# A change to a kernel

A Trainium2 kernel in raw Bass. Each change is traced through the code before it is run; then its result is given, and at the end why.

## The inputs

From the reference program:

~~~python
D_MODEL = 1024
BATCH = 1
SEQ = 256
DEPTH = 2
HEAD_DIM = 64
MLA_HEADS = 8
MLA_Q_RANK = 256
MLA_KV_RANK = 128
MLA_NOPE = 64
MLA_ROPE = 32
MLA_V = 64
DSA_HEADS = 4
IDX_HEADS = 8
IDX_DIM = 32
DSA_TOPK_MAX = 256
DIL_CONFIGS = ((128, 1), (512, 4), (2048, 16))
DIL_HEADS = 4
MIX_WIDTH = (MLA_HEADS + DSA_HEADS + DIL_HEADS) * HEAD_DIM
ROPE_THETA = 500000.0
ROT_HEAD_DIMS = HEAD_DIM // 4
ROT_IDX_DIMS = IDX_DIM // 4
Q_BLOCK = 128
N_GROUPS = 4
EXPERTS_PER_GROUP = 8
TOP_K_IN_GROUP = 2
EXPERT_HIDDEN = 256
DEEPNORM_ALPHA = (2.0 * DEPTH) ** 0.25
DEEPNORM_BETA = (8.0 * DEPTH) ** -0.25
LN_EPS = 1e-5
RMS_EPS = 1e-6
NEG_INF = -1e30
IN_SPLITS = (MLA_Q_RANK, MLA_KV_RANK, MLA_ROPE,
             DSA_HEADS * HEAD_DIM, HEAD_DIM, HEAD_DIM,
             IDX_HEADS * IDX_DIM, IDX_DIM, IDX_HEADS,
             3 * len(DIL_CONFIGS) * DIL_HEADS * HEAD_DIM)
IN_COLS = sum(IN_SPLITS)
GRID_W = 64
CTX_LEN = 256
N_MIXERS = 3
D_FF = 4 * D_MODEL
GLA_HEADS = 4
def setup_inputs(seed=0):
    out = dict(first_inputs(seed))
    for name, value in second_inputs(seed + 1).items():
        if name != "x":
            out[name + "_2"] = value
    return out
def setup_inputs(seed=0):
    import zlib
    import numpy as np
    out = dict(_drawn_inputs(seed))
    spreads = {}
    factors = {'mla_q_norm': 8.0,
     'mla_kv_norm': 8.0,
     'router_group_b': 8.0,
     'router_expert_b': 7.84,
     'gla_b_a2_2': 5.053,
     'gla_norm_2': 23.309,
     'ssd_conv_b_2': 8.0,
     'ssd_d_2': 8.0,
     'ssd_norm_2': 27.277}
    for name, (base, spread) in spreads.items():
        noise = np.random.default_rng([zlib.crc32(name.encode()), seed]).standard_normal(out[name].shape)
        drawn = base * np.exp(spread * noise) if base else spread * noise
        out[name] = __import__('jax').numpy.asarray(drawn.astype(out[name].dtype))
    for name, factor in factors.items():
        out[name] = (out[name] * factor).astype(out[name].dtype)
    return out
~~~

## The kernel

This version passes the check below. Parts that the changes do not touch are left out, as marked.

~~~python
import math
from contextlib import ExitStack
import numpy as np
import concourse.bass as bass
from concourse import mybir
F32 = mybir.dt.float32
F32R = mybir.dt.float32r
I32 = mybir.dt.int32
ALU = mybir.AluOpType
ACT = mybir.ActivationFunctionType
AX = mybir.AxisListType.X
P = 128
D = 1024
KT = D // P
# ... lines 15 to 26 left out
DIL_COLS = 12 * HD
CHUNK = 512
N_IN = -(-IN_COLS // CHUNK)
QH = NOPE + ROPE
GROUPS, EXP_PER, NEXP, EH = 4, 8, 32, 256
# ... lines 32 to 37 stand in the diff
NFREQ = HALF_M + HALF_H + HALF_I
def host_constants():
    out = {}
    out["ident"] = np.eye(P, dtype=np.float32)
    perm = np.zeros((P, P), np.float32)
# ... lines 43 to 47 left out
    for t in range(TT):
# ... lines 49 to 51 left out
        for n, ok in enumerate(kinds):
# ... lines 53 to 55 left out
    for half in (HALF_M, HALF_H, HALF_I):
# ... lines 57 to 64 left out
    route[:, MC_E32:MC_E32 + NEXP] = 32 * np.arange(NEXP)
    route[:, MC_OVR:MC_OVR + NEXP] = NEXP * 32 - 32 - 32 * np.arange(NEXP)
# ... lines 67 to 72 left out
def bc(ap, axis, n):
    v = ap.unsqueeze(axis)
    shape = list(v.shape)
    shape[axis] = n
    return v.broadcast_to(shape)
class Ring:
# ... lines 79 to 82 left out
    def plan(self, key, bank):
        self.at[key] = (bank, self.uses[bank])
        self.uses[bank] += 1
    def bank(self, key):
        return self.at[key][0]
    def claim(self, eng, key, l=0, step=0):
        b, i = self.at[key]
        eng.wait_ge(self.empty[b], l * self.uses[b] + (i + 1) + step)
    def filled(self, eng, key, l=0, step=0):
        b, i = self.at[key]
        eng.wait_ge(self.full[b], l * self.uses[b] + (i + 2) + step)
    def read(self, eng, key, l=0, step=0):
        b, i = self.at[key]
        eng.wait_ge(self.empty[b], l * self.uses[b] + (i + 2) + step)
    def fill_done(self, ins, key):
        ins.then_inc(self.full[self.at[key][0]], 1)
    def read_done(self, ins, key):
        ins.then_inc(self.empty[self.at[key][0]], 1)
def plan_block1(full, empty):
# ... lines 102 to 122 left out
    for n, k in enumerate(keys):
        r.plan(k, n % 8)
    r.plan(("rank",), 7)
    for c in range(4):
        r.plan(("ga", 0, c), 4 + c)
# ... lines 128 to 144 stand in the diff
        place = [ctx]
        def sb(name, shape, dt=F32):
            return place[0].enter_context(nc.sbuf_tensor(name, shape, dt))
        def sem(name):
            return ctx.enter_context(nc.semaphore(name))
        ident, tab = c["ident"], c["tab"]
        bank = c["banks"]
# ... lines 152 to 165 left out
        RC = sb("RC", [P, MC_COLS])
        OVI = sb("OVI", [1, 32], I32)
        ABIAS = sb("ABIAS", [P, 12, P])
        place[0] = ExitStack()
        WD = sb("WD", [P, 2, KT, CHUNK])
# ... lines 171 to 189 left out
        XH = sb("XH", [P, TT, KT, P], F32R)
        XL = sb("XL", [P, TT, KT, P], F32R)
        XG = [sb(f"XG{s}", [P, KT, PAIR]) for s in range(2)]
        WA = [sb(f"WA{h}", [P, 4, 2, 4, EH]) for h in range(2)]
# ... lines 194 to 200 stand in the diff
        SLOT = sb("SLOT", [P, 2, TT])
        SLOTP = sb("SLOTP", [P, PAIRS, 2 * TT])
        IDF = sb("IDF", [1, 32])
        SELT = sb("SELT", [P, TT, PAIR])
        IDC = SELT[0:1].rearrange("p t n -> p (t n)").rearrange("p (j e) -> p j e", j=16)
        SELG = sb("SELG", [P, TT, PAIR], F32R)
# ... lines 207 to 216 stand in the diff
        w_in = [sem(f"a_dense_landed{s}") for s in range(2)]
        pieces = ("first", "second", "down")
        landed = [sem(f"a_{k}_weights_landed") for k in pieces]
        used = [sem(f"a_{k}_weights_used") for k in pieces]
# ... lines 221 to 241 left out
        ids_rdy = sem("a_overflow_ids")
        selg_rdy = sem("a_gather_selector")
        silu_rdy = sem("a_silu")
        swt_rdy = sem("a_scatter_selector")
# ... lines 246 to 252 left out
        def piece(what, part, first, g0, g1):
            if what == 2:
                return down_w[bass.ds(first, g1 - g0)].rearrange("e p k n -> p e k n"), WC[:, g0:g1]
            src = (gate_w, up_w)[part][bass.ds(first, g1 - g0), :, 4 * what:4 * what + 4, :]
            return src.rearrange("e p k f -> p e k f"), WA[what][:, g0:g1, part]
# ... lines 258 to 263 left out
        def chunk_src(l, n, half):
# ... lines 265 to 275 left out
            if n < ADA0 + 12:
                n0 = (n - ADA0) * CHUNK
                src = io["ada_w_2"].rearrange("l (k p) n -> l p k n", p=P)[bass.ds(l, 1), :, 4 * half:4 * half + 4, n0:n0 + CHUNK]
                return one(src), WD[:, n % 2, 4 * half:4 * half + 4, :]
            n0 = (n - MIX0) * CHUNK
            src = io["w_o"].rearrange("l (k p) n -> l p k n", p=P)[bass.ds(l, 1), :, 4 * half:4 * half + 4, n0:n0 + CHUNK]
# ... lines 282 to 284 left out
        def _(sp):
            for s in full + empty + used + [xs_free, xg_free]:
                sp.sem_inc(s, 1)
            sp.sem_inc(start, 1)
            sp.dma_start(MASK[:], io["masks"]).then_inc(mask_in, 16)
            sp.dma_start(RC[:], io["route"]).then_inc(mask_in, 16)
            with sp.Fori(0, DEPTH, 1) as l:
                for n in range(NCH):
                    if n >= 2:
                        r.filled(sp, last_use[n - 2], l)
                    else:
                        sp.wait_ge((xs_free, xg_free)[n], l + 1)
                    for half in range(2):
# ... lines 298 to 322 stand in the diff
            pool.wait_ge(abias_zero, 1)
            with pool.Fori(0, DEPTH, 1) as l:
                lay = bass.ds(l, 1)
                pool.wait_ge(x_ready, 2 * TT * l + TT)
                pool.nop(nofuse=True)
# ... lines 328 to 341 left out
                for n, name in enumerate(("ln1_g", "ln1_b")):
                    pool.dma_start(LN[:, n, :].unsqueeze(1), io[name][lay, :].partition_broadcast(P)).then_inc(ln_in, 16)
                pool.wait_ge(arow, l + 1)
                pool.nop(nofuse=True)
# ... lines 346 to 349 left out
                pool.nop(nofuse=True)
# ... lines 351 to 363 left out
        def _(pe):
            pe.wait_ge(start, 1)
            def turn(l, key, blocks, step=P):
                r.claim(pe, key, l)
                pe.nop(nofuse=True)
                for j, src in enumerate(blocks):
                    m = src.shape[1]
                    last = nc.tensor.transpose(bank[r.bank(key)][0:m, j * P:(j + 1) * P], src, ident[:])
                r.fill_done(last, key)
# ... lines 373 to 386 left out
            def values(g, h, k):
                if g < 2:
                    return VM[:, k, (4 * g + h) * HD:(4 * g + h + 1) * HD]
                if g < 5:
                    c0 = C_DIL + 2 * DIL_COLS + ((g - 2) * 4 + h) * HD
                    return U[:, k, c0:c0 + HD]
                return U[:, k, C_BV:C_BV + HD]
# ... lines 394 to 406 left out
            def scores(l, u):
# ... lines 408 to 415 left out
                per = 4 if t == 0 else 2
# ... lines 417 to 433 left out
            def outputs(l, u):
                g, t = divmod(u, 2)
                key = ("o", u)
                for j in range(t + 1):
                    r.read(pe, ("pT", u, j), l)
                r.claim(pe, key, l)
                for h in range(4):
                    for k in range(t + 1):
                        last = nc.tensor.matmul(bank[r.bank(key)][:, h * HD:(h + 1) * HD],
                                                PT[:, u % 2, h, k * P:(k + 1) * P], values(g, h, k),
                                                start=(k == 0), stop=(k == t))
                r.fill_done(last, key)
            def ada_chunk(l, u):
# ... lines 447 to 449 left out
                r.claim(pe, key, l)
# ... lines 451 to 454 left out
                r.fill_done(last, key)
            def ranks(l):
# ... lines 457 to 459 left out
                r.claim(pe, key, l)
                before, ones = RC[:, MC_LT:MC_LT + P], RC[:, MC_ONE:MC_ONE + P]
                nc.tensor.matmul(out[:, 0:NEXP], before, MS[:, 0, :], start=True, stop=True)
                nc.tensor.matmul(out[:, NEXP:2 * NEXP], before, MS[:, 1, :], start=True, stop=False)
                nc.tensor.matmul(out[:, NEXP:2 * NEXP], ones, MS[:, 0, :], start=False, stop=True)
                for t in range(TT):
# ... lines 466 to 472 stand in the diff
                    for k in (2 * half, 2 * half + 1):
                        for t in range(TT):
                            for part, x in enumerate((XH, XL)):
                                last = nc.tensor.matmul(bank[r.bank(key)][:, (k % 2) * PAIR:(k % 2 + 1) * PAIR],
# ... lines 477 to 506 stand in the diff
                    key = ("row", n)
                    pe.wait_ge(diag_rdy, 2 * l + n + 1)
                    r.claim(pe, key, l)
                    for s in range(2):
                        for t in range(TT):
                            c0 = (2 * s + t) * P
# ... lines 513 to 521 stand in the diff
                    key = ("d", i, n)
                    r.claim(pe, key, l)
                    for f in range(2):
                        for g in range(4):
                            last = nc.tensor.matmul(bank[r.bank(key)][32 * g:32 * g + 32, :],
                                                    HS[:, f * P + 32 * g:f * P + 32 * g + 32],
                                                    WC[:, g, f, n * CHUNK:(n + 1) * CHUNK], start=(f == 0), stop=(f == 1))
# ... lines 529 to 535 stand in the diff
                    for n in range(2):
                        key = ("y", t, n)
# ... lines 538 to 545 stand in the diff
                    pe.wait_ge(x_ready, 2 * TT * l + t + 1)
                    for h in range(2):
                        turn(l, ("xT", t, h), [X[:, t, (4 * h + j) * P:(4 * h + j + 1) * P] for j in range(4)])
                for t in range(TT):
                    for h in range(2):
                        r.read(pe, ("xT", t, h), l)
                for n in range(N_IN):
                    pe.wait_ge(w_in[n % 2], l * 16 * NCH + 32 * (n // 2) + 32)
                    w = min(CHUNK, IN_COLS - n * CHUNK)
# ... lines 555 to 558 left out
                for t in range(TT):
                    turn(l, ("cT", t), [CQN[:, t, j * P:(j + 1) * P] for j in range(3)])
# ... lines 561 to 582 left out
                for t in range(TT):
                    n = (t + 1) * P
                    per = 4 if t == 0 else 2
# ... lines 586 to 594 left out
                for u in range(12):
# ... lines 596 to 601 left out
                    outputs(l, u)
                pe.wait_ge(o_ready, l + 1)
                for t in range(TT):
                    for h in range(2):
                        turn(l, ("oT", t, h), [O[:, t, (4 * h + j) * P:(4 * h + j + 1) * P] for j in range(4)])
# ... lines 607 to 609 left out
                for n in range(2):
                    m = MIX0 + n
                    pe.wait_ge(w_in[m % 2], l * 16 * NCH + 32 * (m // 2) + 32)
                    for t in range(TT):
                        dense(l, ("mix", n, t), [XT[:, k, t * P:(t + 1) * P] for k in range(KT)],
                              [WD[:, m % 2, k, :] for k in range(KT)], CHUNK)
                for t in range(TT):
                    pe.wait_ge(x_ready, 2 * TT * l + TT + t + 1)
                    for h in range(2):
                        turn(l, ("x2T", t, h), [X[:, t, (4 * h + j) * P:(4 * h + j + 1) * P] for j in range(4)])
# ... lines 620 to 622 left out
                pe.wait_ge(consts_in, (l + 1) * 16 * 9)
                for t in range(TT):
                    dense(l, ("rout", t), [XT[:, k, t * P:(t + 1) * P] for k in range(KT)],
                          [RW[:, k, :] for k in range(KT)], NROUT)
# ... lines 627 to 642 stand in the diff
            def copy(l, key, dst, src, func=ACT.Copy):
                r.filled(act, key, l)
                r.read_done(nc.scalar.activation(dst, src, func), key)
            def copy_turns(l, name, dst):
                for t in range(TT):
                    for h in range(2):
                        key = (name, t, h)
                        copy(l, key, dst[:, 4 * h:4 * h + 4, t * P:(t + 1) * P],
                             bank[r.bank(key)][:, :].rearrange("p (k n) -> p k n", k=4))
            def group_copies(l, g):
                dd = QH if g < 2 else HD
                for what, dst in (("qT", QT), ("kT", KTt)):
                    for t in range(TT):
# ... lines 656 to 660 left out
                        if what == "kT" and g == 5:
                            copy(l, key, dst[0:dd, g % 2, 0, :], bank[r.bank(key)][0:dd, 0:SEQ])
                        else:
                            copy(l, key, dst[0:dd, g % 2, :, t * P:(t + 1) * P],
# ... lines 665 to 671 stand in the diff
                    w = min(CHUNK, IN_COLS - n * CHUNK)
                    for t in range(TT):
                        key = ("u", n, t)
                        copy(l, key, U[:, t, n * CHUNK:n * CHUNK + w], bank[r.bank(key)][:, 0:w])
                act.wait_ge(sq_in, 3 * l + 1)
                nc.scalar.activation(ST[:, 4:8], ST[:, 0:4], ACT.Sqrt).then_inc(sq_out, 1)
                for t in range(TT):
                    key = ("cT", t)
                    copy(l, key, CQT[:, :, t * P:(t + 1) * P], bank[r.bank(key)][:, 0:384].rearrange("p (k n) -> p k n", k=3))
                for n in range(2):
                    for t in range(TT):
                        key = ("q", n, t)
                        copy(l, key, QM[:, t, n * 384:(n + 1) * 384], bank[r.bank(key)][:, 0:384])
                for n in range(2):
                    for t in range(TT):
# ... lines 687 to 690 left out
                        r.read_done(nc.scalar.activation(
                            VM[:, t, 256 * n:256 * n + 256].rearrange("p (h d) -> p h d", h=4), b[:, :, NOPE:], ACT.Copy), key)
                for t in range(TT):
                    for h in range(2):
                        key = ("qiT", t, h)
                        copy(l, key, QIT[:, 4 * h:4 * h + 4, t * P:(t + 1) * P],
                             bank[r.bank(key)][0:IDX_D, :].rearrange("p (h n) -> p h n", h=4))
                copy(l, ("kiT",), KIT[:], bank[r.bank(("kiT",))][0:IDX_D, 0:SEQ])
                for t in range(TT):
                    n = (t + 1) * P
                    per = 4 if t == 0 else 2
# ... lines 702 to 708 left out
                for u in range(12):
# ... lines 710 to 720 left out
                    if t == 0:
                        key = ("pT", u, 0)
                        copy(l, key, PT[:, 0, :, 0:P], bank[r.bank(key)][:, :].rearrange("p (h n) -> p h n", h=4))
                    else:
                        for j in range(2):
                            key = ("pT", u, j)
                            copy(l, key, PT[:, 1, 2 * j:2 * j + 2, :], bank[r.bank(key)][:, :].rearrange("p (h n) -> p h n", h=2))
# ... lines 728 to 740 left out
                for half in (0, 2):
                    gathered(l, 0, half)
                for n, rdy in enumerate((slot_rdy, wsel_rdy)):
                    act.wait_ge(rdy, l + 1)
                    for s in range(2):
                        for t in range(TT):
# ... lines 747 to 765 stand in the diff
        def _(v):
            v.wait_ge(start, 1)
            v.wait_ge(mask_in, 32)
            TMP = [PR[:, 0, :, :].rearrange("p h n -> p (h n)"), PR[:, 1, :, :].rearrange("p h n -> p (h n)")]
            def rope(src, heads, half, f0):
# ... lines 771 to 773 left out
                cos = bc(tab[:, 0, :, f0:f0 + half], 2, heads)
                sin = bc(tab[:, 1, :, f0:f0 + half], 2, heads)
                x1, x2 = src[:, :, :, 0:half], src[:, :, :, half:2 * half]
                v.nop(nofuse=True)
# ... lines 778 to 806 left out
            def soften(l, u):
                g, t = divmod(u, 2)
                n = (t + 1) * P
                per = 4 if t == 0 else 2
# ... lines 811 to 825 left out
            def take_out(l, u):
# ... lines 827 to 830 left out
                if 2 <= g < 5:
                    return r.read_done(nc.vector.tensor_copy(OG[:, t, g - 2, :], src), key)
# ... lines 833 to 836 left out
                r.read_done(nc.vector.tensor_tensor(
                    O[:, t, c0:c0 + 256].rearrange("p (h d) -> p h d", h=4), src.rearrange("p (h d) -> p h d", h=4),
                    bc(ST[:, 24:28], 2, HD), ALU.mult), key)
            def first_max(dst, src, n, at):
                mx = ST[:, 28:30]
                nc.vector.tensor_reduce(mx, src, AX, ALU.max)
                v.drain()
                nc.vector.tensor_tensor(dst, src, bc(mx, 2, n), ALU.is_equal)
                v.drain()
                nc.vector.tensor_tensor(dst, dst, bc(c["ramp"][:, 0:n], 1, TT), ALU.mult)
                v.drain()
                nc.vector.tensor_reduce(ST[:, 30:32], dst, AX, ALU.max)
                v.drain()
                nc.vector.tensor_tensor(dst, dst, bc(ST[:, 30:32], 2, n), ALU.is_equal)
                v.drain()
# ... lines 852 to 858 stand in the diff
                for t in range(TT):
                    nc.vector.tensor_scalar(SELT[:, t, :], iota, SLOTP[:, j, t:t + 1], None, ALU.is_equal)
                v.drain()
                for t in range(TT):
                    last = nc.vector.scalar_tensor_tensor(SELG[:, t, :], iota, SLOTP[:, j, TT + t:TT + t + 1], SELT[:, t, :],
                                                          ALU.is_equal, ALU.add)
                last.then_inc(selg_rdy, 1)
            def scatter_selector(l, i):
                pq = RC[:, MC_PQ + i:MC_PQ + i + 1]
                for s in range(2):
                    nc.vector.scalar_tensor_tensor(SWT[:, s, :], ROW[:, s, :], pq, ROW[:, 2 + s, :], ALU.is_equal, ALU.mult)
                v.drain()
                nc.vector.tensor_tensor(SWT[:, 0, :], SWT[:, 0, :], SWT[:, 1, :], ALU.add).then_inc(swt_rdy, 1)
            def slots(l):
                key = ("rank",)
# ... lines 874 to 883 stand in the diff
                nc.vector.tensor_tensor(OV[:, 2, :], OV[:, 1, :], OV[:, 0, :], ALU.subtract)
                v.drain()
                nc.vector.scalar_tensor_tensor(OV[:, 3, :], OV[:, 2, :], 32.0, RC[:, MC_OVR:MC_OVR + NEXP], ALU.mult, ALU.add)
                v.drain()
                r.read_done(nc.vector.scalar_tensor_tensor(RS[:, 1], rank, 32.0, bc(OV[:, 3, :], 1, TT), ALU.is_ge, ALU.mult), key)
# ... lines 889 to 891 left out
                nc.vector.tensor_tensor(RSEL[:], M12[:], bc(RS[:, 0], 1, 2), ALU.mult)
                v.drain()
                nc.vector.tensor_reduce(SLOT[:], RSEL[:], AX, ALU.add).then_inc(slot_rdy, 1)
                v.drain()
                nc.vector.tensor_tensor(SLOTP[:], bc(SLOT[:].rearrange("p s t -> p (s t)"), 1, PAIRS),
                                        bc(RC[:, MC_PAIR:MC_PAIR + PAIRS], 2, 2 * TT), ALU.subtract)
                v.drain()
            def overflow_ids(l):
                j16 = RC[0:1, MC_J:MC_J + 16]
                v.drain()
                nc.vector.tensor_tensor(IDC, bc(OV[0:1, 1, :], 1, 16), bc(j16, 2, NEXP), ALU.is_le)
                nc.vector.tensor_scalar(IDF[:, 16:32], j16, OV[0:1, 1, NEXP - 1:NEXP], None, ALU.is_lt)
                v.drain()
                nc.vector.tensor_reduce(IDF[:, 0:16], IDC, AX, ALU.add)
                v.drain()
                nc.vector.tensor_scalar(IDF[:, 0:16], IDF[:, 0:16], NEXP - 1.0, None, ALU.min)
                v.drain()
                nc.vector.tensor_copy(OVI[:], IDF[:]).then_inc(ids_rdy, 1)
            v.drain().then_inc(x_ready, TT)
            nc.vector.memset(ABIAS[:], 0.0).then_inc(abias_zero, 1)
            with v.Fori(0, DEPTH, 1) as l:
# ... lines 913 to 946 left out
                for t in range(TT):
                    n = (t + 1) * P
                    m0 = 0 if t == 0 else P
                    per = 4 if t == 0 else 2
# ... lines 951 to 1022 left out
                nc.vector.tensor_tensor(RT[:, 1, :, 0:GROUPS], lg, bc(ST[:, 28:30], 2, GROUPS), ALU.subtract).then_inc(rexp_in, 1)
# ... lines 1024 to 1028 left out
                nc.vector.tensor_reduce(les, RT[:, 3, :, 0:NEXP].rearrange("p t (g e) -> p t e g", g=GROUPS), AX, ALU.add)
# ... lines 1030 to 1038 left out
                v.nop(nofuse=True)
                for s, hot in enumerate((hot1, hot2)):
                    nc.vector.tensor_tensor(M12[:, s].rearrange("p t (g e) -> p t g e", g=GROUPS),
                                            bc(ghot, 3, EXP_PER), bc(hot, 2, GROUPS), ALU.mult)
# ... lines 1043 to 1045 left out
                nc.vector.tensor_reduce(ST[:, 32:34], RT[:, 1, :, 0:GROUPS], AX, ALU.add)
# ... lines 1047 to 1050 left out
                nc.vector.reciprocal(ST[:, 36:38], ST[:, 32:34])
                v.drain()
                nc.vector.tensor_tensor(ST[:, 38:40], ST[:, 36:38], ST[:, 20:22], ALU.mult).then_inc(wsel_rdy, 1)
                slots(l)
# ... lines 1055 to 1079 stand in the diff
                        xs = X[:, t, n * CHUNK:(n + 1) * CHUNK]
                        r.filled(v, key, l)
                        r.read_done(nc.vector.scalar_tensor_tensor(xs, xs, ALPHA, bank[r.bank(key)][:, :], ALU.mult, ALU.add), key)
                layer_norm(l, 3, x_ready)
def setup(nc, io, c, X):
    ident, snake, ramp, tab = c["ident"], c["snake"], c["ramp"], c["tab"]
    with ExitStack() as ctx:
        def sb(name, shape, dt=F32):
            return ctx.enter_context(nc.sbuf_tensor(name, shape, dt))
# ... lines 1089 to 1100 left out
        def _(sp):
            sp.dma_start(posi[:].unsqueeze(2), io["positions"].rearrange("b (t p) -> p t b", p=P), allow_slow_non_contiguous=True).then_inc(loaded, 16)
            sp.dma_start(freq[:], io["freqs"].partition_broadcast(P)).then_inc(loaded, 16)
            sp.dma_start(ramp[:], io["ramp"].partition_broadcast(P)).then_inc(loaded, 16)
            sp.dma_start(ident[:], io["ident"]).then_inc(loaded, 16)
            sp.dma_start(snake[:], io["snake"]).then_inc(loaded, 16)
            sp.dma_start(X[:], io["x"][0].rearrange("(t p) n -> p t n", p=P)).then_inc(loaded, 16)
            sp.dma_start(vecs[:, :, 0], io["c_2"][0].rearrange("(k p) -> p k", p=P), allow_slow_non_contiguous=True).then_inc(loaded, 16)
            sp.dma_start(vecs[:, :, 1], io["c_ctx_2"].rearrange("(k p) -> p k", p=P), allow_slow_non_contiguous=True).then_inc(loaded, 16)
            sp.wait_ge(loaded, 128)
# ... lines 1111 to 1144 left out
def constants(nc, ctx):
    def sb(name, shape):
        return ctx.enter_context(nc.sbuf_tensor(name, shape, F32))
# ... lines 1148 to 1151 left out
SLOTS = 2
# ... lines 1153 to 1159 left out
SDI, SH, SG_, SR_, SN = 2048, 32, 8, 4, 128
# ... lines 1161 to 1166 left out
        self.src, self.width, self.last = src, width, last
# ... lines 1168 to 1281 left out
def block2(nc, io, c, XA, dram_cum, dram_ada):
    with ExitStack() as ctx:
        def sb(name, shape, dt=F32):
            return ctx.enter_context(nc.sbuf_tensor(name, shape, dt))
        def sem(name):
            return ctx.enter_context(nc.semaphore(name))
        ident, snake, bank = c["ident"], c["snake"], c["banks"]
# ... lines 1289 to 1292 left out
        W = sb("W", [P, SLOTS, KT, CHUNK])
# ... lines 1294 to 1302 left out
        with ExitStack() as mlp:
            def ml(name, shape, dt=F32R):
                return mlp.enter_context(nc.sbuf_tensor(name, shape, dt))
# ... lines 1306 to 1312 left out
        with ExitStack() as conv:
            for name, n in (("ahead_of_XHI", 14336), ("XHI", 4096), ("ahead_of_PHI", 5120), ("PHI", 3072)):
                part = conv.enter_context(nc.sbuf_tensor(name, [P, n], F32R))
# ... lines 1316 to 1327 left out
        V = carve(4096).rearrange("p (t n) -> p t n", t=4)
        G = carve(4096).rearrange("p (t n) -> p t n", t=4)
# ... lines 1330 to 1335 left out
        S = carve(512).rearrange("p (z n) -> p z n", z=2)
# ... lines 1337 to 1351 left out
        XTOK = carve(8192).rearrange("p (t n) -> p t n", t=4)
# ... lines 1353 to 1381 left out
        landed = [sem(f"b_weights_landed{s}") for s in range(SLOTS)]
# ... lines 1383 to 1435 left out
        def piece_used(eng, i, q):
# ... lines 1437 to 1442 left out
            else:
                eng.wait_ge(sum_used, silent.index((i, q)) + 1)
# ... lines 1445 to 1448 left out
        def _(sp):
            for s in full + empty:
                sp.sem_inc(s, 1)
            sp.sem_inc(start, 1)
            for n, key in enumerate(order):
                if n >= SLOTS:
                    old = order[n - SLOTS]
                    if chunks[old].last is None:
                        sp.wait_ge(part_done, partial.index(old) + 1)
                    elif isinstance(chunks[old].last, int):
                        sp.wait_ge(lo_done, chunks[old].last)
                    else:
                        r.filled(sp, chunks[old].last)
                for half in range(2):
                    if key[0] == "f2":
                        dst = rows_view(n % SLOTS)[:, 2 * half:2 * half + 2, :]
                        src = chunks[key].src[:, 2 * half:2 * half + 2, :]
                    else:
                        dst = W[:, n % SLOTS, 4 * half:4 * half + 4, 0:chunks[key].width]
                        src = chunks[key].src[:, 4 * half:4 * half + 4, :]
                    sp.dma_start(dst, src).then_inc(landed[n % SLOTS], 16)
# ... lines 1470 to 1518 left out
        def _(pe):
            pe.wait_ge(start, 1)
            def weights(key):
                n = number[key]
                pe.wait_ge(landed[n % SLOTS], 32 * (n // SLOTS + 1))
# ... lines 1524 to 1526 left out
            def turn(key, j, src):
                m = src.shape[1]
                k = src.shape[0]
                return nc.tensor.transpose(bank[r.bank(key)][0:m, j * P:j * P + k], src, ident[0:k, 0:k])
# ... lines 1531 to 1614 left out
            def part(what, n, ts):
# ... lines 1616 to 1810 left out
        def _(act):
            act.wait_ge(start, 1)
            def copy(key, dst, src, func=ACT.Copy, **kw):
                r.filled(act, key)
                r.read_done(nc.scalar.activation(dst, src, func, **kw), key)
# ... lines 1816 to 1837 left out
            def high_parts(i):
                for q, (kind, b, *rest) in enumerate(STEPS_F):
                    if q % 4 == 0:
                        n = number[(kind, i, b)]
                        act.wait_ge(landed[n % SLOTS], 32 * (n // SLOTS + 1))
# ... lines 1843 to 1870 left out
            def part(what, n, ts):
                dst, func = (V, ACT.Copy) if what == "gv" else (G, ACT.Silu)
# ... lines 1873 to 1905 left out
            def conv_high(m):
                n = number[("sc", m // 4)]
                if m % 4 == 0:
                    act.wait_ge(landed[n % SLOTS], 32 * (n // SLOTS + 1))
# ... lines 1910 to 1960 left out
            for g in range(SG_):
# ... lines 1962 to 1965 left out
                for jt in range(2):
                    act.wait_ge(seg_rdy, 2 * g + jt + 1)
                    for z in range(2):
                        i0, i1 = (jt * P, SEQ) if z == 0 else (0, (jt + 1) * P)
                        for h in range(4):
                            col = z * SH + 4 * g + h
# ... lines 1972 to 1983 left out
        def _(v):
# ... lines 1985 to 2015 left out
            def ffn(i, nt):
# ... lines 2017 to 2024 left out
                def hidden(b, j):
                    key = ("f1", i, 4 * b + j)
                    src = bank[r.bank(key)][:, 0:nt * P]
                    v.drain()
                    hf, hh = HF[:, 0:nt * P], HH[b % 2][:, j, 0:nt * P]
                    r.filled(v, key)
                    if b >= 2:
                        piece_used(v, i, STEPS_F.index(("f2", b - 2, 1, 1)))
                    nc.vector.tensor_scalar(hf, src, 0.0, None, ALU.max)
                    v.drain()
                    nc.vector.tensor_tensor(hf, hf, src, ALU.mult)
                    v.drain()
                    nc.vector.tensor_copy(hh, hf)
                    v.drain()
                    r.read_done(nc.vector.tensor_tensor(HL[b % 2][:, j, 0:nt * P], hf, hh.bitcast(F32), ALU.subtract), key)
# ... lines 2040 to 2262 left out
            nc.vector.tensor_tensor(DA[:], DT[:], bc(DROW[:, 1, :], 1, 4), ALU.mult).then_inc(da_rdy, 1)
# ... lines 2264 to 2290 left out
            def group_finish(g):
                key = ("cb", g)
                for jt in range(2):
                    v.wait_ge(seg_exp, 2 * g + jt + 1)
                    for h in range(4):
                        for z in range(2):
                            col = z * SH + 4 * g + h
# ... lines 2298 to 2301 left out
                    for h in range(4):
                        col = SH + 4 * g + h
# ... lines 2304 to 2343 left out
            Y = XTOK[:, 0:2, :]
# ... lines 2345 to 2368 left out
def hybrid_kernel(nc, io, out):
    with ExitStack() as ctx:
        c = constants(nc, ctx)
        XA = ctx.enter_context(nc.sbuf_tensor("XA", [P, 4, D], F32))
        X = XA[:, 0:TT, :]
# ... lines 2374 to 2383 left out
        def _(sp):
            sp.dma_start(out[0].rearrange("(t p) n -> p t n", p=P), X).then_inc(stored, 16)
            sp.wait_ge(stored, 16)
# ... lines 2387 to 2401 left out
~~~

## The check

Each version is built for the chip and then run in the instruction-level simulator with its race detector on. The run must end, and the outputs must be finite and agree with the reference within bounds. A version can fail by a data race, a semaphore race, a deadlock, NaN or inf, wrong values, a read of memory that it has not written, or a refusal by the build. The simulator fills memory that was never written with NaN and refuses most reads of bytes that still belong to an earlier tile. The race detector takes semaphore waits and drains, with what follows from them, as order. Queue order serves between TensorE's matmuls and transposes, except in the row-tile case below; on another engine it does not order a compute instruction's write after an earlier compute instruction's read, whatever the distance. It also counts as data races, when nothing orders them, two engines on one PSUM bank and 32-partition quadrant, reads included; two matmuls from different row tiles of one tiling mode into one bank and quadrant; and two Pool instructions in which different Q7 cores both read or both write the same 16 partitions, the cores being counted from each operand's start partition. A wait on an engine's compute instruction covers its earlier compute instructions. Most reads of SBUF or PSUM bytes last written under another tensor's name are refused, padding included.

## Change 1, to the kernel above

~~~diff
--- before.py
+++ after.py
@@ -32,6 +32,10 @@
 NROUT = GROUPS + NEXP
 QUADS, MQ, PAIR = 12, 8, 256
 PAIRS = QUADS // 2
+STEPS_E = [(0, None), (1, 8), (2, None), (3, 9), (4, None), (5, 10), (6, 11), (7, None)]
+TURN_OF = {q: n for n, q in enumerate(q for step in STEPS_E for q in step if q is not None)}
+GATHER_IN = {0: 4, 1: 1, 3: 2, 4: 5, 5: 3}
+GATHERS = [0] + list(GATHER_IN.values())
 MC_IOTA, MC_LT, MC_ONE, MC_E32, MC_OVR, MC_THR, MC_J, MC_PAIR, MC_PQ = 0, 256, 384, 512, 544, 576, 584, 600, 606
 MC_COLS = 618
 HALF_M, HALF_H, HALF_I = 16, 8, 4
@@ -128,17 +132,23 @@
     for t in range(TT):
         for n in range(2):
             r.plan(("y", t, n), 2 * t + n)
-    for i in range(QUADS):
-        r.plan(("gu", i), 4)
-        if i == 0:
+    for a, o in STEPS_E:
+        r.plan(("gu", a), 4)
+        if o is not None:
+            r.plan(("gu", o), 5)
+        if a == 0:
             for n in range(2):
                 r.plan(("row", n), 6 + n)
-        if i % 2 == 0 and i // 2 + 1 < PAIRS:
+        if a in GATHER_IN:
             for c in range(4):
-                r.plan(("ga", i // 2 + 1, c), 6 + c % 2)
-        r.plan(("hT", i), 5)
+                r.plan(("ga", GATHER_IN[a], c), 6 + c % 2)
+        r.plan(("hT", a), 6)
         for n in range(2):
-            r.plan(("d", i, n), 6 + n)
+            r.plan(("d", a, n), 6 + n)
+        if o is not None:
+            r.plan(("hT", o), 6)
+            for n in range(2):
+                r.plan(("d", o, n), 6 + n)
     return r
 def block1(nc, io, c, X, dram_ada):
     with ExitStack() as ctx:
@@ -194,7 +204,6 @@
         WC = sb("WC", [P, 4, 2, D])
         M12 = sb("M12", [P, 2, TT, NEXP])
         MS = sb("MS", [P, TT, NEXP])
-        NGT = sb("NGT", [P, NEXP, 7])
         OV = sb("OV", [P, 4, NEXP])
         RS = sb("RS", [P, 2, TT, NEXP])
         RSEL = sb("RSEL", [P, 2, TT, NEXP])
@@ -207,10 +216,11 @@
         DG = sb("DG", [P, 2, 2, TT, P])
         ROW = sb("ROW", [P, 4, SEQ])
         SG = sb("SG", [P, EH])
-        H = sb("H", [P, 2, P])
+        H = [sb(f"H{s}", [P, 2, P]) for s in range(2)]
         HS = sb("HS", [P, 2 * P])
         Y = sb("Y", [P, D])
         SWT = sb("SWT", [P, 2, SEQ])
+        NGT = SWT[:].rearrange("p s n -> p (s n)")[:, 0:7 * NEXP].rearrange("p (e m) -> p e m", m=7)
         full = [sem(f"a_full{b}") for b in range(8)]
         empty = [sem(f"a_empty{b}") for b in range(8)]
         r = plan_block1(full, empty)
@@ -298,25 +308,37 @@
                         src, dst = chunk_src(l, n, half)
                         sp.dma_start(dst, src).then_inc(w_in[n % 2], 16)
                 sp.wait_ge(o_ready, l + 1)
-                for i in range(MQ):
-                    for k in range(3):
-                        sp.wait_ge(used[k], l * QUADS + (i + 1))
-                        for part in range(2):
+                def load(q, k, ids, on):
+                    sp.wait_ge(used[k], l * QUADS + (TURN_OF[q] + 1))
+                    for part in range(1 if k == 2 and q >= MQ else 2):
+                        if q < MQ:
                             g0, g1 = (2 * part, 2 * part + 2) if k == 2 else (0, 4)
-                            src, dst = piece(k, part, l * NEXP + (4 * i + g0), g0, g1)
+                            src, dst = piece(k, part, l * NEXP + (4 * q + g0), g0, g1)
                             sp.dma_start(dst, src).then_inc(landed[k], 16)
-                sp.wait_ge(ids_rdy, l + 1)
-                sp.nop(nofuse=True)
-                for i in range(MQ, QUADS):
-                    tiles = [4 * (i - MQ) + g for g in range(4)]
-                    ids = [sp.value_load(OVI[0:1, j:j + 1], min_val=0, max_val=NEXP - 1) for j in tiles]
-                    on = [sp.value_load(OVI[0:1, 16 + j:17 + j], min_val=0, max_val=1) for j in tiles]
-                    for k in range(3):
-                        sp.wait_ge(used[k], l * QUADS + (i + 1))
-                        for g in range(4):
-                            for part in range(1 if k == 2 else 2):
+                        else:
+                            for g in range(4):
                                 src, dst = piece(k, part, l * NEXP + ids[g], g, g + 1)
                                 sp.dma_start(dst, src, cond=on[g]).then_inc(landed[k], 16)
+                for k in range(3):
+                    load(0, k, None, None)
+                for a, o in STEPS_E:
+                    ids = on = None
+                    if o is not None:
+                        if o == MQ:
+                            sp.wait_ge(ids_rdy, l + 1)
+                            sp.nop(nofuse=True)
+                        tiles = [4 * (o - MQ) + g for g in range(4)]
+                        ids = [sp.value_load(OVI[0:1, j:j + 1], min_val=0, max_val=NEXP - 1) for j in tiles]
+                        on = [sp.value_load(OVI[0:1, 16 + j:17 + j], min_val=0, max_val=1) for j in tiles]
+                    for k in range(2):
+                        if o is not None:
+                            load(o, k, ids, on)
+                        if a + 1 < MQ:
+                            load(a + 1, k, None, None)
+                    if o is not None:
+                        load(o, 2, ids, on)
+                    if a + 1 < MQ:
+                        load(a + 1, 2, None, None)
         @block.gpsimd
         def _(pool):
             pool.wait_ge(start, 1)
@@ -466,7 +488,7 @@
                     last = nc.tensor.matmul(out[:, 2 * NEXP:3 * NEXP], ones, MS[:, t, :], start=(t == 0), stop=(t == 1))
                 r.fill_done(last, key)
             def gather(l, j):
-                pe.wait_ge(selg_rdy, l * PAIRS + (j + 1))
+                pe.wait_ge(selg_rdy, l * PAIRS + (GATHERS.index(j) + 1))
                 for half in range(4):
                     key = ("ga", j, half)
                     r.claim(pe, key, l)
@@ -477,30 +499,35 @@
                                                         x[:, t, k, :], SELG[:, t, :],
                                                         start=(t == 0 and part == 0), stop=(t == 1 and part == 1))
                     r.fill_done(last, key)
-                if j == PAIRS - 1:
+                if j == GATHERS[-1]:
                     pe.drain().then_inc(xs_free, 1)
             def weights_landed(l, k, i):
                 per = 64 if k == 2 else 128
-                pe.wait_ge(landed[k], l * (32 * MQ + per * (QUADS - MQ))
-                           + (32 * (i + 1) if i < MQ else 32 * MQ + per * (i - MQ + 1)))
-            def gate_up(l, i):
-                key = ("gu", i)
-                xg = XG[(i // 2) % 2]
-                for half in range(4):
-                    r.read(pe, ("ga", i // 2, half), l)
-                r.claim(pe, key, l)
-                for k in range(KT):
-                    if k % 4 == 0:
-                        weights_landed(l, k // 4, i)
-                    for g in range(4):
-                        col = (i % 2) * P + 32 * g
-                        last = nc.tensor.matmul(bank[r.bank(key)][32 * g:32 * g + 32, :], xg[:, k, col:col + 32],
-                                                WA[k // 4][:, g, :, k % 4, :], start=(k == 0), stop=(k == KT - 1))
-                    if k == 3:
-                        last.then_inc(used[0], 1)
-                r.fill_done(last, key)
-                pe.drain().then_inc(used[1], 1)
-                if i == QUADS - 1:
+                done = [q for q in TURN_OF if TURN_OF[q] <= TURN_OF[i]]
+                pe.wait_ge(landed[k], l * (32 * MQ + per * (QUADS - MQ)) + sum(32 if q < MQ else per for q in done))
+            def gate_up(l, a, o):
+                quads = (a,) if o is None else (a, o)
+                pair = max((q // 2 for q in quads), key=GATHERS.index)
+                for half in range(0 if pair == 0 else 2, 4):
+                    r.read(pe, ("ga", pair, half), l)
+                for part in range(2):
+                    for q in quads:
+                        key = ("gu", q)
+                        weights_landed(l, part, q)
+                        if part == 0:
+                            r.claim(pe, key, l)
+                        xg = XG[0 if q < MQ else 1]
+                        for k in range(4):
+                            for g in range(4):
+                                col = (q % 2) * P + 32 * g
+                                last = nc.tensor.matmul(bank[r.bank(key)][32 * g:32 * g + 32, :], xg[:, 4 * part + k, col:col + 32],
+                                                        WA[part][:, g, :, k, :], start=(part == 0 and k == 0), stop=(part == 1 and k == 3))
+                        if part == 0:
+                            last.then_inc(used[0], 1)
+                        else:
+                            r.fill_done(last, key)
+                            pe.drain().then_inc(used[1], 1)
+                if a == MQ - 1:
                     pe.drain().then_inc(xg_free, 1)
             def rows(l):
                 for n in range(2):
@@ -513,9 +540,10 @@
                             last = nc.tensor.matmul(bank[r.bank(key)][:, c0:c0 + P], RC[:, MC_ONE:MC_ONE + P],
                                                     DG[:, n, s, t, :], start=True, stop=True)
                     r.fill_done(last, key)
+            def turn_hidden(l, i):
+                r.read(pe, ("gu", i), l)
+                turn(l, ("hT", i), [H[i // MQ][:, f, :] for f in range(2)])
             def down(l, i):
-                r.read(pe, ("gu", i), l)
-                turn(l, ("hT", i), [H[:, f, :] for f in range(2)])
                 r.read(pe, ("hT", i), l)
                 weights_landed(l, 2, i)
                 for n in range(2):
@@ -529,7 +557,7 @@
                     r.fill_done(last, key)
                 pe.drain().then_inc(used[2], 1)
             def combine(l, i):
-                pe.wait_ge(swt_rdy, l * QUADS + (i + 1))
+                pe.wait_ge(swt_rdy, l * QUADS + (TURN_OF[i] + 1))
                 for n in range(2):
                     r.read(pe, ("d", i, n), l)
                 for t in range(TT):
@@ -538,8 +566,8 @@
                         if i == 0:
                             r.claim(pe, key, l)
                         last = nc.tensor.matmul(bank[r.bank(key)][:, :], SWT[:, 0, t * P:(t + 1) * P], Y[:, n * CHUNK:(n + 1) * CHUNK],
-                                                start=(i == 0), stop=(i == QUADS - 1), skip_group_check=True)
-                        if i == QUADS - 1:
+                                                start=(i == 0), stop=(i == MQ - 1), skip_group_check=True)
+                        if i == MQ - 1:
                             r.fill_done(last, key)
             with pe.Fori(0, DEPTH, 1) as l:
                 for t in range(TT):
@@ -627,16 +655,21 @@
                 ranks(l)
                 pe.wait_ge(xl_done, l + 1)
                 gather(l, 0)
-                for i in range(QUADS):
-                    gate_up(l, i)
-                    if i == 0:
+                for a, o in STEPS_E:
+                    gate_up(l, a, o)
+                    if a == 0:
                         rows(l)
                     else:
-                        combine(l, i - 1)
-                    if i % 2 == 0 and i // 2 + 1 < PAIRS:
-                        gather(l, i // 2 + 1)
-                    down(l, i)
-                combine(l, QUADS - 1)
+                        combine(l, a - 1 if STEPS_E[a - 1][1] is None else STEPS_E[a - 1][1])
+                    if a in GATHER_IN:
+                        gather(l, GATHER_IN[a])
+                    turn_hidden(l, a)
+                    down(l, a)
+                    if o is not None:
+                        turn_hidden(l, o)
+                        combine(l, a)
+                        down(l, o)
+                combine(l, MQ - 1)
         @block.scalar
         def _(act):
             act.wait_ge(start, 1)
@@ -665,7 +698,7 @@
                                  bank[r.bank(key)][0:dd, :].rearrange("p (h n) -> p h n", h=4))
             def gathered(l, j, half):
                 key = ("ga", j, half)
-                copy(l, key, XG[j % 2][:, 2 * half:2 * half + 2, :], bank[r.bank(key)][:, :].rearrange("p (k n) -> p k n", k=2))
+                copy(l, key, XG[j // 4][:, 2 * half:2 * half + 2, :], bank[r.bank(key)][:, :].rearrange("p (k n) -> p k n", k=2))
             with act.Fori(0, DEPTH, 1) as l:
                 copy_turns(l, "xT", XT)
                 for n in range(N_IN):
@@ -747,19 +780,26 @@
                             by = SLOT[:, s, t:t + 1] if n == 0 else ST[:, 36 + 2 * s + t:37 + 2 * s + t]
                             last = nc.scalar.activation(DG[:, n, s, t, :], ident[:], ACT.Copy, scale=by)
                     last.then_inc(diag_rdy, 1)
-                for i in range(QUADS):
-                    key = ("gu", i)
+                def silu(q):
+                    key = ("gu", q)
                     r.filled(act, key, l)
                     nc.scalar.activation(SG[:], bank[r.bank(key)][:, 0:EH], ACT.Silu).then_inc(silu_rdy, 1)
-                    if i == 0:
+                for a, o in STEPS_E:
+                    silu(a)
+                    if o is not None:
+                        silu(o)
+                    if a == 0:
                         for n in range(2):
                             key = ("row", n)
                             copy(l, key, ROW[:, 2 * n:2 * n + 2, :], bank[r.bank(key)][:, :].rearrange("p (s n) -> p s n", s=2))
-                    if i % 2 == 0 and i // 2 + 1 < PAIRS:
+                    if a in GATHER_IN:
                         for half in (0, 2):
-                            gathered(l, i // 2 + 1, half)
-                    copy(l, ("hT", i), HS[:], bank[r.bank(("hT", i))][:, 0:2 * P])
-                    copy(l, ("d", i, 0), Y[:, 0:CHUNK], bank[r.bank(("d", i, 0))][:, :])
+                            gathered(l, GATHER_IN[a], half)
+                    copy(l, ("hT", a), HS[:], bank[r.bank(("hT", a))][:, 0:2 * P])
+                    copy(l, ("d", a, 0), Y[:, 0:CHUNK], bank[r.bank(("d", a, 0))][:, :])
+                    if o is not None:
+                        copy(l, ("hT", o), HS[:], bank[r.bank(("hT", o))][:, 0:2 * P])
+                        copy(l, ("d", o, 0), Y[:, 0:CHUNK], bank[r.bank(("d", o, 0))][:, :])
                 act.wait_ge(sq_in, 3 * l + 3)
                 nc.scalar.activation(ST[:, 10:12], ST[:, 8:10], ACT.Sqrt).then_inc(sq_out, 1)
         @block.vector
@@ -852,7 +892,7 @@
             def gathered(l, j, half):
                 key = ("ga", j, half)
                 r.filled(v, key, l)
-                r.read_done(nc.vector.tensor_copy(XG[j % 2][:, 2 * half:2 * half + 2, :],
+                r.read_done(nc.vector.tensor_copy(XG[j // 4][:, 2 * half:2 * half + 2, :],
                                                   bank[r.bank(key)][:, :].rearrange("p (k n) -> p k n", k=2)), key)
             def gather_selector(l, j):
                 iota = RC[:, MC_IOTA:MC_IOTA + PAIR]
@@ -874,10 +914,10 @@
                 r.filled(v, key, l)
                 rank = bank[r.bank(key)][:, 0:TT * NEXP].rearrange("p (t e) -> p t e", t=TT)
                 count = bank[r.bank(key)][:, TT * NEXP:(TT + 1) * NEXP]
-                nc.vector.tensor_tensor(NGT[:], bc(count, 2, 7), bc(RC[:, MC_THR:MC_THR + 7], 1, NEXP), ALU.is_gt)
+                nc.vector.tensor_tensor(NGT, bc(count, 2, 7), bc(RC[:, MC_THR:MC_THR + 7], 1, NEXP), ALU.is_gt)
                 nc.vector.tensor_tensor(RS[:, 0], rank, bc(RC[:, MC_E32:MC_E32 + NEXP], 1, TT), ALU.add)
                 v.drain()
-                nc.vector.tensor_reduce(OV[:, 0, :], NGT[:], AX, ALU.add)
+                nc.vector.tensor_reduce(OV[:, 0, :], NGT, AX, ALU.add)
                 v.drain()
                 nc.vector.tensor_tensor_scan(OV[:, 1, :], RC[:, MC_ONE:MC_ONE + NEXP], OV[:, 0, :], 0.0, ALU.mult, ALU.add)
                 v.drain()
@@ -1055,25 +1095,33 @@
                 gather_selector(l, 0)
                 for half in (1, 3):
                     gathered(l, 0, half)
-                gather_selector(l, 1)
                 overflow_ids(l)
-                for i in range(QUADS):
-                    key = ("gu", i)
-                    v.wait_ge(silu_rdy, l * QUADS + (i + 1))
-                    r.read_done(nc.vector.tensor_tensor(H[:], SG[:].rearrange("p (n f) -> p f n", f=2),
+                gather_selector(l, GATHERS[1])
+                def hidden(q):
+                    key = ("gu", q)
+                    v.wait_ge(silu_rdy, l * QUADS + (TURN_OF[q] + 1))
+                    r.read_done(nc.vector.tensor_tensor(H[q // MQ][:], SG[:].rearrange("p (n f) -> p f n", f=2),
                                                         bank[r.bank(key)][:, EH:2 * EH].rearrange("p (n f) -> p f n", f=2), ALU.mult), key)
-                    if i % 2 == 0 and i // 2 + 1 < PAIRS:
-                        for half in (1, 3):
-                            gathered(l, i // 2 + 1, half)
-                    key = ("d", i, 1)
+                def outputs(q):
+                    key = ("d", q, 1)
                     r.filled(v, key, l)
                     r.read_done(nc.vector.tensor_copy(Y[:, CHUNK:], bank[r.bank(key)][:, :]), key)
-                    if i == 0:
+                    if q == 0:
                         for n in range(2):
                             r.read(v, ("row", n), l)
-                    scatter_selector(l, i)
-                    if i % 2 == 1 and (i + 1) // 2 + 1 < PAIRS:
-                        gather_selector(l, (i + 1) // 2 + 1)
+                    scatter_selector(l, q)
+                for a, o in STEPS_E:
+                    hidden(a)
+                    if o is not None:
+                        hidden(o)
+                    if a in GATHER_IN:
+                        for half in (1, 3):
+                            gathered(l, GATHER_IN[a], half)
+                    outputs(a)
+                    if o is not None:
+                        outputs(o)
+                    if a + 1 in GATHER_IN:
+                        gather_selector(l, GATHER_IN[a + 1])
                 for t in range(TT):
                     for n in range(2):
                         key = ("y", t, n)
~~~

### Trace

1. Diff, hunk by hunk.
   - Constants: STEPS_E, TURN_OF, GATHER_IN, GATHERS.
   - `plan_block1`: gu of a main quad on bank 4, gu of an overflow quad on bank 5; hT on 6; d on 6 and 7; ga on 6 and 7.
   - Buffers: NGT becomes a view of SWT, H becomes two tensors, SG stays one `[P, EH]` tensor.
   - SP: `load` in the new order, with waits on `used[k]`, `ids_rdy` moved.
   - PE: `gather` index, `weights_landed`, `gate_up` over two quads, `turn_hidden` split from `down`, `combine` bounds, main loop.
   - ACT: `XG[j // 4]`, `silu` per quad, then the copies.
   - DVE: `XG[j // 4]`, NGT without `[:]`, `overflow_ids` ahead of the second selector, `hidden` and `outputs`.

2. Order tables. TURN_OF is 0:0, 1:1, 8:2, 2:3, 3:4, 9:5, 4:6, 5:7, 10:8, 6:9, 11:10, 7:11, which is 12 entries, equal to QUADS. GATHERS is [0, 4, 1, 2, 5, 3]. Quads 8 and 9 need pair 4, gathered in step 0; quads 2 and 3 need pair 1, gathered in step 1; 4 and 5 need pair 2 (step 3); 10 and 11 need pair 5 (step 4); 6 and 7 need pair 3 (step 5). Each gather precedes its first user.

3. Does a gather overwrite an XG half still in use? XG[0] takes pair 1 in step 1, after `gate_up(l, 1, 8)` has issued quad 1. The copy waits on `r.filled(..., ("ga", 1, c))`, a later PE matmul's completion, and this covers the earlier reads. Pair 5 goes into XG[1] in step 4, after quad 9 of step 3. Both are ordered.

4. Ring order. Step 1 plans gu 1 (bank 4), gu 8 (5), ga 1 on 6,7,6,7, hT 1 (6), d 1 (6,7), hT 8 (6), d 8 (6,7). PE issues gate_up, combine(0), gather(1), turn_hidden(1), down(1), turn_hidden(8), combine(1), down(8), the same order per bank. ACT and DVE read in that order too. Waiting only on halves 2 and 3 of a later gather suffices, because each shares a bank with half 0 or 1 and its claim needed that half to be read.

5. Can SP and PE block each other? In step 1, load(8,0) needs used[0] >= 3, met after quad 1 part 0. Load(2,0) needs 4, met after quad 8 part 0. Load(8,1) needs used[1] >= 3, met after quad 1 part 1, which PE reaches next. Load(8,2) needs used[2] >= 3, after down(1), and load(2,2) needs 4, after down(8). The last trips, 11 then 7, have the same shape. No cycle appears. Landed counts are 32 for main quads, 128 for overflow in k 0 and 1, 64 in k 2, matching `sum(32 if q < MQ else per for q in done)`; the per-layer total is unchanged.

6. NGT in SWT: it holds 224 of 512 floats and is written and reduced in `slots`, with drains, before `scatter_selector` first writes SWT. In layer 1 its write follows the wait on the y banks, filled after combine(7) read SWT. IDC sits in SELT: `overflow_ids` opens with a drain after gather_selector(0), and drains follow its reduce before gather_selector(4). SELG for pair 4 is written after half 3 of gather 0 was filled, so PE had finished reading it. Space changes by +1024 - 896 = +128 bytes per partition; the total cannot be formed.

7. HS, Y and SWT. The hT 8 copy into HS waits on a transpose issued behind down(1). The d 8 copies into Y and the SWT rewrite wait on fills issued behind combine(1). Those fills also close the same-engine write-after-read on SWT through `swt_rdy`, PE and `full`.

8. SG is next. ACT writes it in `nc.scalar.activation(SG[:], ..., ACT.Silu).then_inc(silu_rdy, 1)` and DVE reads it in `hidden`. Does anything hold silu(o) until hidden(a) has read SG? In the old code gu i+1 shared bank 4 with gu i, so PE's claim waited for the `read_done` attached to the DVE multiply. The fill that ACT awaited therefore carried that read.

9. The new step 1 by hand, l = 0.
   - PE claims bank 4 for quad 1, which needs hidden(0) done.
   - PE then claims bank 5 for quad 8. Its previous user is ("ga", 0, 1), so this claim holds nothing about quad 1.
   - PE fills gu 1. ACT runs silu(1), writes SG, and raises `silu_rdy` to 2. DVE's hidden(1) waits for 2 and reads SG.
   - Meanwhile PE goes on: `weights_landed(l, 1, 8)`, matmuls, `r.fill_done(last, ("gu", 8))`.
   - ACT's next instruction is silu(8). Its only wait is `r.filled(act, ("gu", 8), l)`, and it writes the same SG[:].

10. Could the wait for quad 8's weights carry hidden(1) indirectly? SP's load(8,1) waits used[1] >= 3, raised by `pe.drain()` after quad 1's part 1. That gives order with PE only. `ids_rdy` was raised by DVE before hidden(0). PE's wait on `("gu", i)` being read is in `turn_hidden`, after both fills. So no path leads from DVE's read of SG in hidden(1) to ACT's write in silu(8). The DMA time may put them apart in practice, yet elapsed time is not order; the Trainium skill says the engines are parallel and synchronize only through semaphores.

11. The same gap recurs in steps 3, 5 and 6 with (3,9), (5,10) and (6,11). Steps without an overflow quad are sound: the next bank 4 claim waits for hidden(a). After hidden(o), the next step's silu(a) follows a fill issued behind `turn_hidden(o)`, which waits for hidden(o).

12. H[0] and H[1] are separate, so hidden(8) does not disturb the operand of turn_hidden(1). `xs_free` follows gather 3, the last; `xg_free` follows quad 7, the last XG reader. `combine` starts at i = 0 and stops at 7, the first and last in its order.

13. Weighing: queues, counts and ring plan hold. SG is written by ACT for the overflow quad without order against the Vector read for the main quad. A detector that takes only waits and drains as order reports it on any schedule, first at quads 1 and 8 of layer 0. The forecast is a data race.

Verdict before the run: it fails with a data race (chance of passing: 4 in 100).

### Result

The version failed with a data race.

~~~text
RaceCondition: Single-core race (core 0)
WRITE(SG) without proper synchronization with prior op READ(SG) which is DVE instruction #280, but this WRITE is only synchronized with DVE instructions through #271.
Prior Instruction I-5835 : DVE TensorTensor wait:S[a_silu]>=R[DVE_tmp_5428] out=[dt.float32@H0_set:[[256, 128], [1, 256]]] in=[dt.float32@SG_set:[[256, 128], [1, 2], [2, 128]], dt.float32@bank4_set+256:[[512, 128], [1, 2], [2, 128]]] op=AluOpType.mult  update:S[a_empty4]++1
Current Instruction I-4950 : ACT Activation wait:S[a_full5]>=R[Activation_tmp_4947] out=[dt.float32@SG_set:[[256, 128], [1, 256]]] in=[dt.float32@bank5_set:[[512, 128], [1, 256]], 0, 1, 0] func=ActivationFunctionType.Silu  update:S[a_silu]++1
~~~

## Trying a fix

Steps 8 to 10 found this. ACT I-4950 is `silu(o)` writing SG, waiting only on `a_full5`; DVE #280 is `hidden(a)` reading SG, raising `a_empty4`. ACT is ordered only through DVE #271. Waiting for that `a_empty4` count closes all four paired steps and needs no second SG.

~~~diff
--- before.py
+++ after.py
@@ -788,4 +788,5 @@
                     silu(a)
                     if o is not None:
+                        r.read(act, ("gu", a), l)
                         silu(o)
                     if a == 0:
~~~

`r.read` makes ACT wait for the `read_done` on the multiply of `hidden(a)`, so the write of SG follows its read. That multiply needs only `silu(a)` and earlier work, so no cycle arises. The next increment of `a_empty4` comes after a later `silu(a)` on ACT, hence after this wait. No space is added. The remaining risk is a second fault that the race hid, in the reordered loads or the views. Chance of passing: 85 in 100.

The patched version passed the check.

The pass confirms that the wait before `silu(o)` orders the reuse of SG in all four paired steps, within the check; the patched version was not run on a chip. The fault is cured, and two quads still run per step. Given up is the freedom of `silu(o)` to overlap `hidden(a)`. A second SG, indexed as H is, would keep that if room for its 1024 bytes per partition were found; no run tested it.

## Why change 1 failed

The deciding rule is the check's: only waits and drains, with what follows from them, give order between engines. Before the change, the claim of the shared bank 4 protected SG as a side effect. The Trainium skill's architecture overview calls unsynchronized access to the same memory a real hazard, so a chip could compute quad 1 from quad 8's SG (not run).

The trace in hindsight. Steps 8 to 10 decided it, and they hold: the bank 4 claim that used to carry the SG read, the bank 5 claim that does not, and the search for an indirect path through SP. The recurrences in step 11 are the same fault, and the patched version closes them, since the added line stands inside the loop. Its pass also bears out, for the simulator, the ring plan, load order, NGT view and gather order of steps 3 to 7 and 12. The space total in step 6 rested on left-out lines; the build accepted it.

To carry over. When a change gives a second item its own PSUM bank or buffer so that two run in flight, list each single buffer the items still share and check which wait now orders its reuse.
